# ScalarE copies out of the shared PSUM banks in the half-by-half FFN norm and first FFN step: order of the two tile copies, and the waits before the operand-sum copies

A Trainium2 kernel in raw Bass, reviewed for correctness before it was run.

## The reference

~~~python
import math
import jax, jax.numpy as jnp
from jax import lax
import numpy as np
D_MODEL = 1024
BATCH = 1
SEQ = 1024
DEPTH = 2
HEAD_DIM = 64
GRID_W = 64
RMS_EPS = 1e-6
NEG = -1e30
A_HEADS = 8
B_HEADS = 8
DILATED_BRANCHES = ((128, 1), (512, 4), (2048, 16))
WIN_BLOCK = 128
NA_ROWS = 8
NA_COLS = 16
C_HEADS = 16
Q_LORA = 384
KV_LORA = 128
QK_NOPE = 64
QK_ROPE = 32
V_DIM = 64
ROPE_THETA = 10000.0
Q_BLOCK = 128
T5_BUCKETS = 32
T5_MAX_DIST = 1024
T5_HEADS = max(A_HEADS, C_HEADS)
D_FF = -(-8 * D_MODEL // (3 * 256)) * 256
N_EVEN = (DEPTH + 1) // 2
N_ODD = DEPTH // 2
kernel_name = "hybrid_dilated_natten_mla_encoder"
def rmsnorm(x, g):
    xf = x.astype(jnp.float32)
    y = xf * lax.rsqrt(jnp.mean(xf * xf, axis=-1, keepdims=True) + RMS_EPS)
    return (y * g.astype(jnp.float32)).astype(x.dtype)
def t5_bucket(rel):
    half = T5_BUCKETS // 2
    max_exact = half // 2
    n = jnp.abs(rel)
    nf = jnp.maximum(n, max_exact).astype(jnp.float32)
    large = max_exact + (jnp.log(nf / max_exact) / math.log(T5_MAX_DIST / max_exact)
                         * (half - max_exact)).astype(jnp.int32)
    large = jnp.minimum(large, half - 1)
    return jnp.where(rel > 0, half, 0) + jnp.where(n < max_exact, n, large)
def t5_bias(t5_table, rel, n_heads):
    return t5_table[:, :n_heads].T[:, t5_bucket(rel)].astype(jnp.float32)
def dilated_branch(q, k, v, t5_table, window, dil):
    B, S, H, D = q.shape
    side = window // (2 * dil)
    L = S // dil
    nb = -(-L // WIN_BLOCK)
    Lp = nb * WIN_BLOCK
    span = WIN_BLOCK + 2 * side
    def to_sub(a):
        return a.reshape(B, L, dil, H, D).transpose(0, 2, 1, 3, 4)
    qs = jnp.pad(to_sub(q), ((0, 0), (0, 0), (0, Lp - L), (0, 0), (0, 0)))
    qs = qs.reshape(B, dil, nb, WIN_BLOCK, H, D)
    kv_pad = ((0, 0), (0, 0), (side, Lp - L + side), (0, 0), (0, 0))
    ks = jnp.pad(to_sub(k), kv_pad)
    vs = jnp.pad(to_sub(v), kv_pad)
    idx = jnp.arange(nb)[:, None] * WIN_BLOCK + jnp.arange(span)[None, :]
    kb = ks[:, :, idx]
    vb = vs[:, :, idx]
    s = jnp.einsum('brnqhd,brnkhd->brnhqk', qs, kb).astype(jnp.float32) * (D ** -0.5)
    j = jnp.arange(span)[None, :] - side - jnp.arange(WIN_BLOCK)[:, None]
    mk = idx - side
    valid = (jnp.abs(j) <= side)[None] & ((mk >= 0) & (mk < L))[:, None, :]
    s = s + t5_bias(t5_table, j * dil, H)[None, None, None]
    s = jnp.where(valid[None, None, :, None], s, NEG)
    m = jnp.max(s, axis=-1, keepdims=True)
    p = jnp.exp(s - m)
    den = jnp.sum(p, axis=-1, keepdims=True)
    o = jnp.einsum('brnhqk,brnkhd->brnqhd', (p / den).astype(v.dtype), vb)
    lse = (m + jnp.log(den))[..., 0]
    o = o.reshape(B, dil, Lp, H, D)[:, :, :L].transpose(0, 2, 1, 3, 4).reshape(B, S, H, D)
    lse = lse.transpose(0, 1, 2, 4, 3).reshape(B, dil, Lp, H)[:, :, :L]
    lse = lse.transpose(0, 2, 1, 3).reshape(B, S, H)
    return o, lse
def dilated_mixture(q, k, v, t5_table):
    outs, lses = [], []
    for window, dil in DILATED_BRANCHES:
        o, l = dilated_branch(q, k, v, t5_table, window, dil)
        outs.append(o)
        lses.append(l)
    w = jax.nn.softmax(jnp.stack(lses, axis=0), axis=0)
    o = jnp.sum(w[..., None] * jnp.stack(outs, axis=0).astype(jnp.float32), axis=0)
    return o.astype(q.dtype)
def neighbourhood_attention(q, k, v, rpb):
    B, S, H, D = q.shape
    rows = S // GRID_W
    kr = min(NA_ROWS, rows)
    kc = NA_COLS
    qg = q.reshape(B, rows, GRID_W, H, D)
    kg = k.reshape(B, rows, GRID_W, H, D)
    vg = v.reshape(B, rows, GRID_W, H, D)
    r = jnp.arange(rows)
    r0 = jnp.clip(r - kr // 2, 0, rows - kr)
    row_idx = r0[:, None] + jnp.arange(kr)[None, :]
    kb = kg[:, row_idx]
    vb = vg[:, row_idx]
    c = jnp.arange(GRID_W)
    c0 = jnp.clip(c - kc // 2, 0, GRID_W - kc)
    col_ok = (c[None, :] >= c0[:, None]) & (c[None, :] < c0[:, None] + kc)
    s = jnp.einsum('brqhd,brkwhd->bhrqkw', qg, kb).astype(jnp.float32) * (D ** -0.5)
    roff = row_idx - r[:, None] + (NA_ROWS - 1)
    coff = jnp.clip(c[None, :] - c[:, None] + (NA_COLS - 1), 0, 2 * NA_COLS - 2)
    bias = rpb[:, roff[:, None, :, None], coff[None, :, None, :]]
    s = s + bias[None].astype(jnp.float32)
    s = jnp.where(col_ok[:, None, :], s, NEG)
    sh = s.shape
    p = jax.nn.softmax(s.reshape(sh[:4] + (kr * GRID_W,)), axis=-1).reshape(sh)
    o = jnp.einsum('bhrqkw,brkwhd->brqhd', p.astype(v.dtype), vb)
    return o.reshape(B, S, H, D)
def even_mixer(h, w_in, rpb, w_out, t5_table):
    B, S, _ = h.shape
    proj = h @ w_in
    a_part = proj[..., :3 * A_HEADS * HEAD_DIM]
    b_part = proj[..., 3 * A_HEADS * HEAD_DIM:]
    qa, ka, va = [t.reshape(B, S, A_HEADS, HEAD_DIM) for t in jnp.split(a_part, 3, axis=-1)]
    qb, kb, vb = [t.reshape(B, S, B_HEADS, HEAD_DIM) for t in jnp.split(b_part, 3, axis=-1)]
    oa = dilated_mixture(qa, ka, va, t5_table)
    ob = neighbourhood_attention(qb, kb, vb, rpb)
    o = jnp.concatenate([oa.reshape(B, S, -1), ob.reshape(B, S, -1)], axis=-1)
    return o @ w_out
def rotate(x, cos, sin):
    half = x.shape[-1] // 2
    x1, x2 = x[..., :half], x[..., half:]
    return jnp.concatenate([x1 * cos - x2 * sin, x1 * sin + x2 * cos], axis=-1)
def mla_mixer(h, w_in, q_norm, w_uq, kv_norm, w_uk, w_uv, w_out, t5_table):
    B, S, _ = h.shape
    H = C_HEADS
    proj = h @ w_in
    cq = rmsnorm(proj[..., :Q_LORA], q_norm)
    ckv = rmsnorm(proj[..., Q_LORA:Q_LORA + KV_LORA], kv_norm)
    kr = proj[..., Q_LORA + KV_LORA:]
    pos = jnp.arange(S, dtype=jnp.float32)
    freqs = ROPE_THETA ** (-jnp.arange(0, QK_ROPE, 2, dtype=jnp.float32) / QK_ROPE)
    ang = pos[:, None] * freqs[None, :]
    cos = jnp.cos(ang).astype(h.dtype)
    sin = jnp.sin(ang).astype(h.dtype)
    q = (cq @ w_uq).reshape(B, S, H, QK_NOPE + QK_ROPE)
    q_nope = q[..., :QK_NOPE]
    q_rope = rotate(q[..., QK_NOPE:], cos[None, :, None], sin[None, :, None])
    k_rope = rotate(kr, cos[None], sin[None])
    k_nope = (ckv @ w_uk).reshape(B, S, H, QK_NOPE)
    v = (ckv @ w_uv).reshape(B, S, H, V_DIM)
    scale = (QK_NOPE + QK_ROPE) ** -0.5
    nb = S // Q_BLOCK
    qn_blocks = q_nope.reshape(B, nb, Q_BLOCK, H, QK_NOPE).transpose(1, 0, 2, 3, 4)
    qr_blocks = q_rope.reshape(B, nb, Q_BLOCK, H, QK_ROPE).transpose(1, 0, 2, 3, 4)
    kpos = jnp.arange(S)
    def block(args):
        qn, qr, i = args
        s = (jnp.einsum('bqhd,bkhd->bhqk', qn, k_nope)
             + jnp.einsum('bqhd,bkd->bhqk', qr, k_rope)).astype(jnp.float32) * scale
        qpos = i * Q_BLOCK + jnp.arange(Q_BLOCK)
        s = s + t5_bias(t5_table, kpos[None, :] - qpos[:, None], H)[None]
        p = jax.nn.softmax(s, axis=-1)
        return jnp.einsum('bhqk,bkhd->bqhd', p.astype(v.dtype), v)
    o = lax.map(block, (qn_blocks, qr_blocks, jnp.arange(nb)))
    o = o.transpose(1, 0, 2, 3, 4).reshape(B, S, H * V_DIM)
    return o @ w_out
def swiglu(h, w_gate, w_up, w_down):
    return (jax.nn.silu(h @ w_gate) * (h @ w_up)) @ w_down
def setup_inputs(seed: int = 0) -> dict:
    key = jax.random.key(seed)
    ks = jax.random.split(key, 20)
    f32 = jnp.float32
    def w(k, shape, fan_in):
        return jax.random.normal(k, shape, f32) * (fan_in ** -0.5)
    def gain(k, shape):
        return 1.0 + 0.01 * jax.random.normal(k, shape, f32)
    mix_a_b = (A_HEADS + B_HEADS) * HEAD_DIM
    return {
        "x": jax.random.normal(ks[0], (BATCH, SEQ, D_MODEL), f32),
        "t5_table": 0.1 * jax.random.normal(ks[1], (T5_BUCKETS, T5_HEADS), f32),
        "attn_norm": gain(ks[2], (DEPTH, D_MODEL)),
        "ffn_norm": gain(ks[3], (DEPTH, D_MODEL)),
        "even_w_in": w(ks[4], (N_EVEN, D_MODEL, 3 * mix_a_b), D_MODEL),
        "na_rpb": 0.1 * jax.random.normal(ks[5], (N_EVEN, B_HEADS, 2 * NA_ROWS - 1, 2 * NA_COLS - 1), f32),
        "even_w_out": w(ks[6], (N_EVEN, mix_a_b, D_MODEL), mix_a_b),
        "odd_w_in": w(ks[7], (N_ODD, D_MODEL, Q_LORA + KV_LORA + QK_ROPE), D_MODEL),
        "mla_q_norm": gain(ks[8], (N_ODD, Q_LORA)),
        "mla_w_uq": w(ks[9], (N_ODD, Q_LORA, C_HEADS * (QK_NOPE + QK_ROPE)), Q_LORA),
        "mla_kv_norm": gain(ks[10], (N_ODD, KV_LORA)),
        "mla_w_uk": w(ks[11], (N_ODD, KV_LORA, C_HEADS * QK_NOPE), KV_LORA),
        "mla_w_uv": w(ks[12], (N_ODD, KV_LORA, C_HEADS * V_DIM), KV_LORA),
        "odd_w_out": w(ks[13], (N_ODD, C_HEADS * V_DIM, D_MODEL), C_HEADS * V_DIM),
        "ffn_w_gate": w(ks[14], (DEPTH, D_MODEL, D_FF), D_MODEL),
        "ffn_w_up": w(ks[15], (DEPTH, D_MODEL, D_FF), D_MODEL),
        "ffn_w_down": w(ks[16], (DEPTH, D_FF, D_MODEL), D_FF),
        "final_norm": gain(ks[17], (D_MODEL,)),
    }
def reference(x, t5_table, attn_norm, ffn_norm, even_w_in, na_rpb, even_w_out,
              odd_w_in, mla_q_norm, mla_w_uq, mla_kv_norm, mla_w_uk, mla_w_uv, odd_w_out,
              ffn_w_gate, ffn_w_up, ffn_w_down, final_norm):
    for layer in range(DEPTH):
        h = rmsnorm(x, attn_norm[layer])
        if layer % 2 == 0:
            i = layer // 2
            x = x + even_mixer(h, even_w_in[i], na_rpb[i], even_w_out[i], t5_table)
        else:
            i = layer // 2
            x = x + mla_mixer(h, odd_w_in[i], mla_q_norm[i], mla_w_uq[i], mla_kv_norm[i],
                              mla_w_uk[i], mla_w_uv[i], odd_w_out[i], t5_table)
        h = rmsnorm(x, ffn_norm[layer])
        x = x + swiglu(h, ffn_w_gate[layer], ffn_w_up[layer], ffn_w_down[layer])
    return rmsnorm(x, final_norm)
_drawn_inputs = setup_inputs
def setup_inputs(seed=0):
    import zlib
    import numpy as np
    out = dict(_drawn_inputs(seed))
    spreads = {}
    factors = {'t5_table': 4.676,
     'attn_norm': 8.0,
     'ffn_norm': 5.646,
     'na_rpb': 4.706,
     'mla_q_norm': 8.0,
     'mla_kv_norm': 8.0,
     'final_norm': 5.748}
    for name, (base, spread) in spreads.items():
        noise = np.random.default_rng([zlib.crc32(name.encode()), seed]).standard_normal(out[name].shape)
        drawn = base * np.exp(spread * noise) if base else spread * noise
        out[name] = __import__('jax').numpy.asarray(drawn.astype(out[name].dtype))
    for name, factor in factors.items():
        out[name] = (out[name] * factor).astype(out[name].dtype)
    return out
~~~

## The kernel before

This version failed with a data race:

~~~text
PsumBankConflict: PSUM bank conflict (core 0): DVE READ(psD) and the earlier Activation READ(psD) both use PSUM bank 4, partitions 0-31, and nothing orders them: the earlier instruction is Activation instruction #569 and engine DVE is only synchronized with Activation instructions through #568. Two engines may not access one 2048-byte PSUM bank within the same 32-partition quadrant at the same time, reads included and whether or not their bytes overlap (here partitions 0-127 on Activation and 0-127 on DVE): the bank is one single-ported RAM per partition and the hardware does not arbitrate. On trn2 the NEFF runs to completion and NRT reports TRAINIUM_NC_ERROR_TYPE_PSUM_COLLISION (NRT_EXEC_COMPLETED_WITH_ERR, code 1004), a colliding read can return corrupted data and a colliding Activation or DVE write is mostly dropped; measured for every pairing of a PE write, an Activation read or write and a DVE read or write in one block, clean across quadrants and across banks. Order the two with a semaphore wait, or put them on different banks. (neuron-cc's scheduler fences such pairs, in a pass concourse does not run; Tile serializes the accesses to each PSUM bank.)
Prior Instruction I-15317 : ACT Activation out=[dt.float32@times_f1_set:[[4096, 128], [1, 512]]] in=[dt.float32@psD_set:[[2048, 128], [1, 512]], 0, 1, 0] func=ActivationFunctionType.Copy  update:S[s_cp]++1
[cut]
~~~

Parts that the change does not touch are left out, as marked.

~~~python
from contextlib import ExitStack
import concourse.bass as bass
from concourse import mybir
F32 = mybir.dt.float32
F32R = mybir.dt.float32r
ALU = mybir.AluOpType
ACT = mybir.ActivationFunctionType
P = 128
SEQ = 1024
DM = 1024
KT = DM // P
HALF = SEQ // 2
QB = SEQ // P
HD = 64
DFF = 2816
NA_PAIRS = 4
NC_PAIRS = 8
A_COLS = 3 * 8 * HD
QT, KVT, ROPE = 3, 1, 32
UQ = HD + ROPE
C_SCALE = float(UQ) ** -0.5
EPS = 1e-6
GRID = 64
NROW = 14
PADW = 128
BIG = 3.0e38
TW = SEQ + SEQ - P
REL = 2 * SEQ
NSTEP = 2 * QB
PAIRS = 8
TILES = PAIRS * NSTEP
GROUPS = TILES // 2
NFF = DFF // (2 * P)
NSB = 3
TB_0 = NSB * SEQ
OFF_B = TB_0 + 2 * TW
SIN = TB_0 + 2 * TW
ONEHOT, T5E, VREL, PADT = 0, 2 * SEQ, 4 * SEQ, 6 * SEQ
RESULTS = ((1, 1), (0, 0), (0, 1), (1, 0))
B22, T1, T2, T3, T4, B11, B21 = range(7)
TIMES = (B11, T2, T1, T3, B21, B22, T4)
BLOCKS = {"gate": (4, 5, 0, 1), "up": (0, 1, 2, 3), "down": (2, 3, 4, 5)}
UNITS = 18
FIRST_RESULTS = ((0, 0), (1, 0), (0, 1), (1, 1))
LO, HI = 0, 1
# ... lines 46 to 55 left out
NORM = {"sq": 8, "sqm": 7, "ms": 2, "sr": 2, "rr": 2, "nt": 16, "nh": 16, "nl": 16}
NORM_F = {"sq": 16, "sqm": 14, "ms": 2, "sr": 2, "rr": 2, "nt": 16, "cp": 16, "tt": 16, "nh": 32, "nl": 32}
EARLY = {"proj_0": (0, 1, 2, 3, 4, 5, 6), "proj_1": (0, 1, 2, 3, 4, 5, 6)}
LATE = {"proj_0": (7,), "proj_1": (7,)}
BACK = {"proj_0": ((0, 1, 2, 3), (4, 5, 6, 7)), "proj_1": ((0, 1, 2, 3), (4, 5, 6, 7))}
PROJ = {"st0": 8, "st1": 8, "whi": 16, "ws": 16, "sc": 16, "xa": 16,
        "xr0": 1, "xr1": 1}
LOOP = {"sb0": 2, "sb1": 2, "sb2": 2, "sb3": 2, "sb4": 2, "sb5": 2, "whi": UNITS, "ws": UNITS, "sm": 8, "pu": 14,
        "post": 14, "pc": 2, "sl": 4, "pr": 4, "ah": 4, "al": 4, "dn": 16, "xa": 16}
FFN = times(NFF - 1, LOOP)
# ... lines 66 to 68 left out
PHASES = [
# ... lines 70 to 84 left out
PRIME = {"al": 8, "ws": 20, "sc": 20, "sqm": 2, "dn": 16, "sl": 8, "pr": 8, "xa": 16, "pu": 20, "post": 14, "pc": 4, "sm": 8}
DMAS = {"pk", "st0", "st1", "sb0", "sb1", "sb2", "sb3", "sb4", "sb5", "ol0", "ol1", "xr0", "xr1", "cs", "yo0", "yo1"}
# ... lines 87 to 93 left out
BASE = count_bases()
# ... lines 95 to 104 left out
ORDER_C = (2, 0, 3, 1, 4, 5, 6, 7)
STEPS_C = {5: 2, 6: 0, 7: 3, 8: 1, 9: 4, 11: 5, 13: 6, 15: 7}
PLAIN_C, ROTARY_C, FIRST_C = (0, 1, 4, 5), (2, 3), (2, 3, 4)
# ... lines 108 to 112 left out
FIRST_EVEN, KEPT_EVEN = (0, 2, 4, 1, 3, 5), (0, 2, 1, 3)
# ... lines 114 to 134 left out
def build(nc, x, t5, gains, w_even, rpb, w_even_out, w_odd, w_uq, w_uk, w_uv, w_odd_out, w_gate, w_up,
          w_down, eye, flip, onehot, cos, sin, mask_b, out):
    ctx = ExitStack()
    with ctx:
        def sb(name, shape, dt):
            return ctx.enter_context(nc.sbuf_tensor(name, shape, dt))
# ... lines 141 to 151 left out
        with ExitStack() as shared:
            def sh(name, shape, dt):
                return shared.enter_context(nc.sbuf_tensor(name, shape, dt))
# ... lines 155 to 168 left out
        W = sb("W", [P, 2, 2, KT * P], F32R)
        with nc.sbuf_tensor("xin", [P, KT, SEQ], F32) as xin:
# ... lines 171 to 178 left out
        PT = pt[:, :].rearrange("p (s k u q) -> p s k u q", s=2, k=QB, u=3)
# ... lines 180 to 184 left out
        psS = [ctx.enter_context(nc.psum_tensor(f"psS{b}", [P, SEQ], F32)) for b in range(2)]
        psD_all = ctx.enter_context(nc.psum_tensor("psD", [P, 4 * HALF], F32))
# ... lines 187 to 197 left out
        def bank(part, n):
            return banks[part][n % 3]
        def kept_row(j, h):
            if h == 0:
                return times_f[T1 if j < 4 else T2][:, j % 4, LO, :]
# ... lines 203 to 205 left out
        park = nc.dram_tensor("park", (P, KT * SEQ), F32, kind="Internal").ap()
        heads = nc.dram_tensor("heads", (DM, SEQ), F32, kind="Internal").ap()
        rel_a = nc.dram_tensor("rel_a", (8, REL), F32, kind="Internal").ap()
        rel_c = nc.dram_tensor("rel_c", (16, REL), F32, kind="Internal").ap()
        offs = nc.dram_tensor("offs", (8 * 15, PADW), F32, kind="Internal").ap()
# ... lines 211 to 216 left out
        S = {k: ctx.enter_context(nc.semaphore("s_" + k)) for k in names}
# ... lines 218 to 782 left out
                        mm = pe.matmul(o, whalf(m % 2, 1, k), h_of(0, k, h), start=False, stop=n == len(ks) - 1)
                    mm.then_inc(S["sc"], 1)
                with pe.Fori(0, 4, 1) as it:
                    for n in range(2):
                        column(n, 0, it, 2)
                for m in range(KT):
                    column(m, 1, 0, 0)
                    if m == 0:
                        mean_of_half(norm, 0)
            def mean_of_half(norm, h):
                pe.wait_ge(S["sqm"], at(norm, "sqm", 7 * (h + 1)))
                if h:
                    pe.wait_ge(S["sr"], at(norm, "sr", 1))
                pe.matmul(psD[3], ones[:, :], rstd[:, h * HALF:(h + 1) * HALF], start=True, stop=True)\
                    .then_inc(S["ms"], 1)
            def first_step(ph, norm):
                pe.wait_ge(S["nl"], at(norm, "nl", 8))
                for u in range(16):
                    h, i, kh = u // 8, u // 2 % 4, u % 2
                    part, e = ("gate", "up")[i % 2], 2 * h + i // 2
                    pe.wait_ge(S["ws"], at(ph, "ws", u + 1))
                    if kh == 0:
                        if h == 0 and i == 2:
                            pe.wait_ge(S["xa"], at(norm, "xa", 0))
                        if h == 1:
                            sem = "pr" if i % 2 else "sl"
                            pe.wait_ge(S[sem], at(ph, sem, (2 if i == 1 else 1) if i % 2 else i // 2 + 1))
                    for k in range(KT // 2):
                        if u in (8, 9):
                            pe.wait_ge(S["nl"], at(norm, "nl", 8 + 4 * kh + k + 1))
                        mm = multiply(first_banks[part][e], u, k, plain_operand(4 * kh, h), kh == 0, kh == 1)
                    mm.then_inc(S["pu"], 1)
                    if u == 0:
                        mean_of_half(norm, 1)
            def multiply(o, u, k, b, first=True, last=True):
                w = slice(k * P, (k + 1) * P)
                hi, lo = times_r[b][:, k, HI, :], times_r[b][:, k, LO, :]
                pe.matmul(o, unit(u, 0)[:, w], hi, start=first and k == 0, stop=False)
                pe.matmul(o, unit(u, 0)[:, w], lo, start=False, stop=False)
                return pe.matmul(o, unit(u, 1)[:, w], hi, start=False, stop=last and k == KT // 2 - 1)
            def matrix(ph, part, it, o, post, pc, freed, norm=None):
                for n, b in enumerate(TIMES):
                    pe.wait_ge(S["ws"], at(ph, "ws", o + n + 1, it, UNITS))
                    if n in freed:
                        sem, count, per = freed[n]
                        pe.wait_ge(S[sem], at(ph, sem, count, it, per))
                    if n == 1 and norm:
                        pe.wait_ge(S["nl"], at(norm, "nl", 28))
                    if n == 3:
                        pe.wait_ge(S["pc"], at(ph, "pc", pc, it, 2))
                    if n in (4, 5):
                        pe.wait_ge(S["post"], at(ph, "post", post + n - 3, it, 14))
                    for k in range(KT // 2):
                        mm = multiply(bank(part, n), o + n, k, b)
                    mm.then_inc(S["pu"], 1)
            def down(ph, it, o):
                pe.wait_ge(S["al"], at(ph, "al", 4, it, 4))
                for d in range(4):
                    pe.wait_ge(S["ws"], at(ph, "ws", o + d + 1, it, UNITS))
                    for n in range(4 * d, 4 * d + 4):
                        pe.wait_ge(S["xa"], at(ph, "xa", n - 1, it, 16))
                        c = slice(n % 2 * HALF, (n % 2 + 1) * HALF)
                        for f in range(2):
                            w = slice(f * 2 * P + n // 2 % 2 * P, f * 2 * P + (n // 2 % 2 + 1) * P)
                            hi, lo = unit(o + d, 0)[:, w], unit(o + d, 1)[:, w]
                            pe.matmul(psD[2 + n % 2], hi, act[:, f, 0, c], start=f == 0, stop=False)
                            pe.matmul(psD[2 + n % 2], hi, act[:, f, 1, c], start=False, stop=False)
                            mm = pe.matmul(psD[2 + n % 2], lo, act[:, f, 0, c], start=False, stop=f == 1)
                        mm.then_inc(S["dn"], 1)
            def ffn(ph, norm):
                first_step(ph, norm)
                with pe.Fori(0, NFF - 1, 1) as it:
                    matrix(ph, "gate", it, 16, 0, 1, {0: ("sl", 4, 4), 1: ("pr", 3, 4), 6: ("sl", 5, 4)}, norm)
                    down(ph, it, 23)
                    matrix(ph, "up", it, 27, 7, 2, {0: ("pr", 4, 4), 6: ("pr", 5, 4)})
                down(ph, NFF - 1, 16)
            proj("proj_0", 0, "norm_f0")
            ffn("ffn_0", "norm_f0")
            pe.wait_ge(S["xa"], at("norm_a1", "xa", 0))
            mean_of_rows("norm_a1", psD[0:2])
            for h in range(2):
                for c in range(2):
                    if h == 0:
                        pe.wait_ge(S["ws"], at("latent", "ws", c + 1))
                    mm = product(psS[c], h, range(KT), lambda s, k, c=c: whalf(c, s, k), h_of,
                                 "norm_a1" if c == 0 else None)
                    if h == 1:
                        mm.then_inc(S["sc"], 1)
            for c in range(2, 5):
                pe.wait_ge(S["ws"], at("latent", "ws", c + 1))
                pe.wait_ge(S["raw"], at("latent", "raw", c - 1))
                for h in range(2):
                    mm = product(psS[c % 2], h, range(KT),
                                 lambda s, k, c=c: whalf(c % 3, s, k, P if c < 4 else ROPE), h_of)
                mm.then_inc(S["sc"], 1)
            mean_square("latent", [QT, KVT])
            def c_product(pair, n):
                kind, h = n // 2, n % 2
                if n == 2:
                    pe.wait_ge(S["ws"], at("attn_c", "ws", 2 * pair + 2))
                if pair:
                    if n == 2:
                        pe.wait_ge(S["v_lo"], 2 * (PAIRS + pair))
                    elif n in (0, 1):
                        pe.wait_ge(S["r_rot"], 2 * pair + n + 1)
                    elif n == 7:
                        pe.wait_ge(S["v_row"], 2 * (PAIRS + pair) + 1)
                    else:
                        pe.wait_ge(S["ev_lo"], left_c(pair, {3: 0, 4: 1, 5: 4, 6: 5}[n]))
                elif kind == 0:
                    pe.wait_ge(S["nl"], at("latent", "nl", 8))
                    pe.wait_ge(S["kr_lo"], at("latent", "kr_lo", 1))
                elif kind == 1:
                    pe.wait_ge(S["nl"], at("latent", "nl", 2 * QT))
                ks, off = ((3,), 2 * QT * P) if kind == 0 else ((3,), 2 * QT * P + P) if kind == 3 else \
                    (range(QT), QT * P if kind == 1 else 0)
                o = c_bank(pair, n)
                for i, k in enumerate(ks):
                    j = 0 if kind in (0, 3) else k
                    hi, lo = whalf(pair % 2, 0, j, off=off), whalf(pair % 2, 1, j, off=off)
                    pe.matmul(o, hi, h_of(0, k, h), start=i == 0, stop=False)
                    pe.matmul(o, hi, h_of(1, k, h), start=False, stop=False)
                    mm = pe.matmul(o, lo, h_of(0, k, h), start=False, stop=i == len(ks) - 1)
                mm.then_inc(S["prod"], 1)
            def c_operands(h):
                qh, ql, kh, kl = latent_ops(h)
                return [(qh, kh), (qh, kl), (ql, kh)]
            for n in ORDER_C:
                c_product(0, n)
            for t in range(-1, TILES + 3):
                pair, step = t // NSTEP, t % NSTEP
                if 2 <= t < TILES + 2:
                    turn_scores(TILES, t - 2, window_c)
                if t + 1 < TILES:
                    nxt = (t + 1) // NSTEP
                    if (t + 1) % NSTEP == 0:
                        if t < 0:
                            pe.wait_ge(S["kr_in"], 160)
                            pe.wait_ge(S["ev2"], 16 * 16)
                            pe.wait_ge(S["ev0"], free_c(0, 5))
                        else:
                            pe.wait_ge(S["ev0"], 16 * landed_c(nxt + 1)[0])
                            pe.wait_ge(S["ev1"], 16 * (landed_c(nxt)[1] + 8))
                    elif t == 0:
                        pe.wait_ge(S["ev_lo"], left_c(0, 5))
                    elif t == 3:
                        pe.wait_ge(S["ev0"], 16 * landed_c(1)[0])
                    elif (t + 1) % NSTEP == 4:
                        pe.wait_ge(S["ev1"], 16 * landed_c(nxt + 1)[1])
                    scores(TILES, t + 1, window_c, c_operands)
                if t >= 4 and t % 2 == 0:
                    values(TILES, (t - 4) // 2, window_c)
                if step in (2, 3) and 0 <= pair < PAIRS:
                    turn_v(TILES, pair, step - 2)
                if filler_c(t):
                    c_product(*filler_c(t))
            proj("proj_1", TILES, "norm_f1")
            ffn("ffn_1", "norm_f1")
            pe.wait_ge(S["xa"], at("last", "xa", 0))
            mean_of_rows("last", psD[0:2])
        @block.scalar
        def _(sc):
            def square(ph, u, src):
                sc.wait_ge(S["sqm"], at(ph, "sqm", u - 1))
                sc.activation(row[:, (u % 2) * HALF:(u % 2 + 1) * HALF], src, ACT.Square)\
                    .then_inc(S["sq"], 1)
            def root(ph, n, u, h, width):
                sc.wait_ge(S["sqm"], at(ph, "sqm", u))
                sc.activation(rstd[:, h * HALF:(h + 1) * HALF], psD[h][:, :], ACT.Sqrt,
                              bias=eps[:, 0:1], scale=1.0 / width).then_inc(S["sr"], 1)
            def keep_hi(ph, u, j, h):
                sc.wait_ge(S["nt"], at(ph, "nt", u + 1))
                sc.activation(hT[:, 0, j, h * HALF:(h + 1) * HALF], psD[2 + u % 2][:, :], ACT.Copy)\
                    .then_inc(S["nh"], 1)
            def squares_of_rows(ph, final):
                for j in range(KT):
                    sc.wait_ge(S["xa"], at(ph, "xa", final(j)))
                    if j >= 3:
                        sc.wait_ge(S["sqm"], at(ph, "sqm", j - 2))
                    to = rstd[:, :] if j == 0 else sq_t[:, j % 2, :]
                    sc.activation(to, x3[:, j, :], ACT.Square).then_inc(S["sq"], 1)
            def roots(ph, to):
                for h in range(2):
                    sc.wait_ge(S["ms"], at(ph, "ms", h + 1))
                    sc.activation(rstd[:, h * HALF:(h + 1) * HALF], to[h][:, :], ACT.Sqrt,
                                  bias=eps[:, 0:1], scale=1.0 / DM).then_inc(S["sr"], 1)
            def square_half(ph, j, h):
                sc.wait_ge(S["xa"], at(ph, "xa", KT * h + j - 2 * KT + 1))
                if j >= 3:
                    sc.wait_ge(S["sqm"], at(ph, "sqm", 7 * h + j - 2))
                elif j:
                    sc.wait_ge(S["sqm"], at(ph, "sqm", 7 * h))
                to = rstd[:, h * HALF:(h + 1) * HALF] if j == 0 else sums[:, j % 2, :]
                sc.activation(to, x3[:, j, h * HALF:(h + 1) * HALF], ACT.Square).then_inc(S["sq"], 1)
            def root_half(ph, h):
                sc.wait_ge(S["ms"], at(ph, "ms", h + 1))
                sc.activation(rstd[:, h * HALF:(h + 1) * HALF], psD[3], ACT.Sqrt, bias=eps[:, 0:1], scale=1.0 / DM)\
                    .then_inc(S["sr"], 1)
            def keep_tile(ph, j, h):
                sc.wait_ge(S["nt"], at(ph, "nt", KT * h + j + 1))
                sc.activation(times_r[plain_operand(j, h)][:, j % 4, HI, :], psD[j % 2], ACT.Copy).then_inc(S["nh"], 1)
                sc.activation(kept_row(j, h), psD[j % 2], ACT.Copy).then_inc(S["cp"], 1)
            def keep_sums_hi(ph, k):
                for n, (i, b) in enumerate(((T1, psD[0]), (T2, psD[1]), (T4, psD[3]))):
                    sc.wait_ge(S["tt"], at(ph, "tt", 4 * k + (1, 2, 4)[n]))
                    sc.activation(times_r[i][:, k, HI, :], b, ACT.Copy).then_inc(S["nh"], 1)
            def keep_last_hi(ph, ff):
                sc.wait_ge(S["pu"], at(ff, "pu", 15))
                for k in range(KT // 2):
                    sc.activation(times_r[T3][:, k, HI, :], mid[:, k, :], ACT.Copy).then_inc(S["nh"], 1)
            sc.wait_ge(S["setup"], 4)
            sc.dma_start(xT[0:33, ONEHOT:ONEHOT + REL], onehot[:, :]).then_inc(S["toh"], 16)
            sc.dma_start(xT[0:32, T5E:T5E + 16], t5[:, :]).then_inc(S["toh"], 16)
            sc.dma_start(xT[0:120, PADT + 48:PADT + 79], rpb[:, :]).then_inc(S["rpb_in"], 16)
            sc.dma_start(gain[:, :], gains[:, :]).then_inc(S["const"], 16)
            sc.dma_start(flip_t[:, :], flip[:, :]).then_inc(S["const"], 16)
            sc.dma_start(eye_t[:, :], eye[:, :]).then_inc(S["const"], 16)
            for j in range(KT):
                sc.wait_ge(S[f"xl{j}"], 16)
                if j >= 3:
                    sc.wait_ge(S["a_add"], j - 2)
                sc.activation(squares[j], xin[:, j, :], ACT.Square).then_inc(S["a_sq"], 1)
            for h in range(2):
                sc.wait_ge(S["a_ms"], h + 1)
                sc.activation(rstd[:, h * HALF:(h + 1) * HALF], psD[h][:, :], ACT.Sqrt,
                              bias=eps[:, 0:1], scale=1.0 / DM).then_inc(S["sr"], 1)
            sc.wait_ge(S["tv"], 2)
            for c in range(4):
                sc.activation(xT[32:48, VREL + c * HALF:VREL + (c + 1) * HALF],
                              psS[c // 2][0:16, (c % 2) * HALF:(c % 2 + 1) * HALF], ACT.Copy).then_inc(S["tc"], 1)
            for h in range(2):
                for j in range(KT):
                    keep_hi("norm_a0", KT * h + j, j, h)
            def exp_scores(t0, t, window):
                sc.wait_ge(S["biased"], t0 + t + 1)
                s = score(t)[:, 0:window(t)[1]]
                sc.activation(s, s, ACT.Exp, bias=mneg[:, t % 4:t % 4 + 1], scale=-1.0,
                              accum_out=den[:, t % 4:t % 4 + 1]).then_inc(S["exped"], 1)
            def keep_p_hi(t0, t, window):
                nt = window(t)[1] // P
                cut = (nt + 1) // 2
                if t >= 3:
                    sc.wait_ge(S["pv"], t0 // 2 + (t - 3) // 2 + 1)
                for b, (j0, j1) in enumerate(((0, cut), (cut, nt))):
                    sc.wait_ge(S["turned"], 2 * (t0 + t) + b + 1)
                    sc.activation(PT[:, 0, j0:j1, t % 3, :], blocks(psT[b][:, 0:(j1 - j0) * P]), ACT.Copy)\
                        .then_inc(S["p_hi"], 1)
            def keep_o_lo(t0, g):
                sc.wait_ge(S["pv"], t0 // 2 + g + 1)
                if g:
                    sc.wait_ge(S["o_sum"], t0 // 2 + g)
                sc.activation(o_lo[:, :], ps_o[HD:P, 0:256], ACT.Copy).then_inc(S["o_lo"], 1)
            def keep_v_row(t0, pair, h, bank):
                n = t0 // 8 + 2 * pair + h
                if pair:
                    sc.wait_ge(S["v_turn"], n - 1)
                sc.activation(row[:, h * HALF:(h + 1) * HALF], bank, ACT.Copy).then_inc(S["v_row"], 1)
            def keep_v_hi(t0, pair, h):
                n = t0 // 8 + 2 * pair + h
                sc.wait_ge(S["v_turn"], n + 1)
                if t0 or pair:
                    sc.wait_ge(S["pv"], t0 // 2 + 8 * pair)
                sc.activation(vv[:, 4 * h:4 * h + 4, :, 0:HD],
                              ps_p[:, :].rearrange("p (k e d) -> p k e d", k=4, e=2), ACT.Copy).then_inc(S["v_hi"], 1)
            def even_evict(pair, n):
                c, h = n // 2, n % 2
                cols, o = slice(h * HALF, (h + 1) * HALF), even_bank(pair, n)
                sc.wait_ge(S["prod"], done_even(pair, n))
                if c == 2:
                    sc.wait_ge(S["ev1"], 16 * 12 * (pair + 1))
                    keep_v_row(0, pair, h, o)
                    return
                sc.wait_ge(S[f"ev{h}"], 16 * (12 * pair + (8 if c else 0)))
                to = split_buf(n)[:, 0, :]
                if c == 0:
                    sc.activation(to, o, ACT.Copy).then_inc(S["ev_hi"], 1)
                else:
                    sc.activation(flipped(to), blocks(o), ACT.Copy, scale=HD ** -0.5).then_inc(S["ev_hi"], 1)
            for n in KEPT_EVEN + (4, 5):
                even_evict(0, n)
            for t in range(TILES + 5):
                pair, step = t // NSTEP, t % NSTEP
                if t and filler_even(t - 1) and filler_even(t - 1)[2]:
                    even_evict(*filler_even(t - 1)[0:2])
                if step in (3, 4) and pair < PAIRS:
                    keep_v_hi(0, pair, step - 3)
                if 2 <= t < TILES + 2:
                    keep_p_hi(0, t - 2, window_even)
                if t >= 5 and t % 2 == 1:
                    keep_o_lo(0, (t - 5) // 2)
                if t < TILES:
                    exp_scores(0, t, window_even)
            def gather_heads(ph, t0):
                late = LATE[ph]
                for b in range(2):
                    sc.wait_ge(S[f"od{b}"], 16 * (t0 + TILES) // 4)
                sc.wait_ge(S["p_lo"], 2 * (t0 + TILES))
                for j in late:
                    sc.dma_start(hT[:, 1, j, :].bitcast(F32), heads[j * P:(j + 1) * P, :])\
                        .then_inc(S["ol1"], 16)
                for b in range(2):
                    sc.dma_start(x3[:, 4 * b:4 * b + 4, :],
                                 (x if ph == "proj_0" else park)[:, 4 * b * SEQ:(4 * b + 4) * SEQ]
                                 .rearrange("p (j t) -> p j t", j=4))\
                        .then_inc(S[f"xr{b}"], 16)
                for j in BACK[ph][1]:
                    if j not in late:
                        sc.wait_ge(S["ol0"], at(ph, "ol0", len(EARLY[ph])))
                    elif j == late[0]:
                        sc.wait_ge(S["ol1"], at(ph, "ol1", len(late)))
                    sc.activation(hT[:, 0, j, :], hT[:, 1, j, :].bitcast(F32), ACT.Copy).then_inc(S["nh"], 1)
            def copy_first(ph, part, it, o, post):
                sc.wait_ge(S["pu"], at(ph, "pu", o + 1, it, 14))
                sc.wait_ge(S["post"], at(ph, "post", post - 16, it, 14))
                sc.activation(m_1, bank(part, 0), ACT.Copy).then_inc(S["pc"], 1)
            def gate(ph, it, o, al):
                sc.wait_ge(S["al"], at(ph, "al", al, it, 4))
                copy_first(ph, "gate", it, o, o - 2)
                for e, (f, h) in enumerate(RESULTS):
                    sc.wait_ge(S["post"], at(ph, "post", o - 16 + e + 4, it, 14))
                    sc.activation(gated(f, h), bank("gate", 3 + e), ACT.Silu).then_inc(S["sl"], 1)
            def up(ph, it, o, ah):
                copy_first(ph, "up", it, o, o - 2)
                for e, (f, h) in enumerate(RESULTS):
                    sc.wait_ge(S["pr"], at(ph, "pr", ah + e + 1, it, 4))
                    sc.activation(act[:, f, 0, h * HALF:(h + 1) * HALF], gated(f, h), ACT.Copy).then_inc(S["ah"], 1)
            def ffn(ph, norm):
                with sc.Fori(0, NFF - 1, 1) as it:
                    sc.wait_ge(S["nl"], at(norm, "nl", 32))
                    gate(ph, it, 16, 4)
                    up(ph, it, 23, 4)
            def silu_first(ph, e):
                f, h = FIRST_RESULTS[e]
                sc.wait_ge(S["pu"], at(ph, "pu", 8 * h + 4 * f + 2))
                sc.activation(gated(f, h), first_banks["gate"][e], ACT.Silu).then_inc(S["sl"], 1)
            def act_hi_first(ph, e):
                f, h = FIRST_RESULTS[e]
                sc.wait_ge(S["pr"], at(ph, "pr", e + 1))
                sc.activation(act[:, f, HI - 1, h * HALF:(h + 1) * HALF], gated(f, h), ACT.Copy).then_inc(S["ah"], 1)
            def norm_and_first_step(ph, ff):
                for j in range(KT):
                    square_half(ph, j, 0)
                for m in range(KT):
                    square_half(ph, m, 1)
                    if m == 0:
                        root_half(ph, 0)
                    if 2 <= m < 6:
                        keep_tile(ph, 2 * m - 4, 0)
                        keep_tile(ph, 2 * m - 3, 0)
                root_half(ph, 1)
                for j in range(KT):
                    keep_tile(ph, j, 1)
                    if j == 3:
                        silu_first(ff, 0)
                act_hi_first(ff, 0)
                silu_first(ff, 1)
                keep_sums_hi(ph, 0)
                act_hi_first(ff, 1)
                keep_sums_hi(ph, 1)
                silu_first(ff, 2)
                keep_sums_hi(ph, 2)
                keep_sums_hi(ph, 3)
                act_hi_first(ff, 2)
                silu_first(ff, 3)
                keep_last_hi(ph, ff)
                act_hi_first(ff, 3)
            gather_heads("proj_0", 0)
            norm_and_first_step("norm_f0", "ffn_0")
            ffn("ffn_0", "norm_f0")
            squares_of_rows("norm_a1", lambda j: 2 * j + 2 - 2 * KT)
            sc.dma_start(park[:, :], xT[:, :]).then_inc(S["pk"], 16)
            roots("norm_a1", psD[0:2])
            for h in range(2):
                for j in range(KT):
                    keep_hi("norm_a1", KT * h + j, j, h)
            sc.wait_ge(S["pk"], at("norm_a1", "pk", 1))
            sc.wait_ge(S["nl"], at("norm_a1", "nl", 16))
            for c in range(5):
                sc.wait_ge(S["sc"], at("latent", "sc", c + 1))
                sc.activation(x3[:, c, :], psS[c % 2][:, :], ACT.Copy).then_inc(S["raw"], 1)
            sc.wait_ge(S["raw"], at("latent", "raw", 5))
            for u in range(2 * QT):
                square("latent", u, x3[:, u % QT, u // QT * HALF:(u // QT + 1) * HALF])
                if u % QT == QT - 1:
                    root("latent", u // QT, u + 1, u // QT, QT * P)
            for h in range(2):
                square("latent", 2 * QT + h, x3[:, QT, h * HALF:(h + 1) * HALF])
            for h in range(2):
                for v in range(h * QT, (h + 1) * QT):
                    keep_hi("latent", v, v % QT, h)
                sc.wait_ge(S["nt"], at("latent", "nt", QT * (h + 1)))
                root("latent", 2 + h, 2 * QT + 1 + h, h, KVT * P)
            for h in range(2):
                keep_hi("latent", 2 * QT + h, QT, h)
            sc.wait_ge(S["rp"], at("latent", "rp", 4))
            sc.activation(latent_ops(0)[2][HD:UQ, :], psS[0][0:ROPE, :], ACT.Copy).then_inc(S["kr_hi"], 1)
            def c_evict(pair, n):
                kind, h, o = n // 2, n % 2, c_bank(pair, n)
                if kind == 1:
                    sc.wait_ge(S["r_rot"], 2 * pair + h + 1)
                else:
                    sc.wait_ge(S["prod"], done_c(pair, n))
                if kind == 3:
                    sc.wait_ge(S["ev1"], 16 * landed_c(pair + 1)[1])
                    keep_v_row(TILES, pair, h, o)
# ... lines 1188 to 1192 left out
                if kind == 0:
                    sc.activation(to, o, ACT.Copy).then_inc(S["ev_hi"], 1)
                elif kind == 1:
                    sc.activation(flipped(to), blocks(rstd[:, h * HALF:(h + 1) * HALF]), ACT.Copy)\
                        .then_inc(S["ev_hi"], 1)
                else:
                    sc.activation(flipped(to), blocks(o), ACT.Copy, scale=C_SCALE).then_inc(S["ev_hi"], 1)
            for n in ORDER_C:
                c_evict(0, n)
# ... lines 1202 to 1221 left out
        def _(ve):
# ... lines 1223 to 1276 left out
            def scaled_half(ph, j, h, g):
                u = KT * h + j
                if j >= 2:
                    ve.wait_ge(S["cp"], at(ph, "cp", u - 1))
                ve.scalar_tensor_tensor(psD[j % 2], x3[:, j, h * HALF:(h + 1) * HALF], gain[:, g + j:g + j + 1], psD[2],
                                        ALU.mult, ALU.mult).then_inc(S["nt"], 1)
# ... lines 1283 to 1287 left out
            def times_sums(ph, k):
                b11, b21 = kept_row(k, 0), kept_row(k + 4, 0)
                b12, b22 = kept_row(k, 1), kept_row(k + 4, 1)
                for n, (to, a, b, seen) in enumerate(((psD[0], b12, b11, 0), (psD[1], b22, psD[0], 1),
                                                      (mid[:, k, :], b22, b12, 0), (psD[3], b21, psD[1], 2))):
                    if seen:
                        ve.wait_ge(S["tt"], at(ph, "tt", 4 * k + seen))
                    ve.tensor_tensor(to, a, b, ALU.subtract).then_inc(S["tt"], 1)
                for n, (i, b) in enumerate(((T1, psD[0]), (T2, psD[1]), (T4, psD[3]))):
                    ve.wait_ge(S["nh"], at(ph, "nh", 17 + 3 * k + n))
                    if n == 2:
                        ve.wait_ge(S["tt"], at(ph, "tt", 4 * k + 4))
                    ve.tensor_tensor(times_r[i][:, k, LO, :], b, times_r[i][:, k, HI, :].bitcast(F32), ALU.subtract)\
                        .then_inc(S["nl"], 1)
# ... lines 1302 to 1317 left out
            def norm_and_first_step(ph, ff, g):
# ... lines 1319 to 1324 left out
                gate_first(ff, 0)
                ve.wait_ge(S["cp"], at(ph, "cp", 16))
                times_sums(ph, 0)
                act_lo_first(ff, 0)
# ... lines 1329 to 1589 left out
def shape_tables(np):
# ... lines 1591 to 1601 left out
    cos = np.tile(np.cos(ang), (P // 16, 1)).astype(np.float32)
    sin = np.tile(np.concatenate([-np.sin(ang), np.sin(ang)]), (P // ROPE, 1)).astype(np.float32)
# ... lines 1604 to 1617 left out
def kernel(x, t5_table, attn_norm, ffn_norm, even_w_in, na_rpb, even_w_out, odd_w_in, mla_q_norm, mla_w_uq,
# ... lines 1619 to 1633 left out
    for name, a in arrays.items():
        a = _np.ascontiguousarray(a)
        ins[f"in_{name}"] = a
        args.append(nc.dram_tensor(f"in_{name}", a.shape, _mybir.dt.from_np(a.dtype), kind="ExternalInput").ap())
    args.append(nc.dram_tensor("out_0", (P, KT * SEQ), F32, kind="ExternalOutput").ap())
# ... lines 1639 to 1642 left out
~~~

## The change

In the FFN norm, VectorE leaves each scaled tile in one of two PSUM banks. ScalarE takes a rounded high part and an exact fp32 copy from it, and VectorE then subtracts to get the low part. The change puts the exact copy first, so the `nh` increment that VectorE awaits comes from ScalarE's last read of the bank. It also holds ScalarE's copies of the Winograd operand sums until VectorE has finished the later sums that read the same banks. The values computed stay the same; only ScalarE's order and waits change.

~~~diff
--- before.py
+++ after.py
@@ -979,13 +979,13 @@
                 sc.activation(rstd[:, h * HALF:(h + 1) * HALF], psD[3], ACT.Sqrt, bias=eps[:, 0:1], scale=1.0 / DM)\
                     .then_inc(S["sr"], 1)
             def keep_tile(ph, j, h):
                 sc.wait_ge(S["nt"], at(ph, "nt", KT * h + j + 1))
+                sc.activation(kept_row(j, h), psD[j % 2], ACT.Copy).then_inc(S["cp"], 1)
                 sc.activation(times_r[plain_operand(j, h)][:, j % 4, HI, :], psD[j % 2], ACT.Copy).then_inc(S["nh"], 1)
-                sc.activation(kept_row(j, h), psD[j % 2], ACT.Copy).then_inc(S["cp"], 1)
             def keep_sums_hi(ph, k):
                 for n, (i, b) in enumerate(((T1, psD[0]), (T2, psD[1]), (T4, psD[3]))):
-                    sc.wait_ge(S["tt"], at(ph, "tt", 4 * k + (1, 2, 4)[n]))
+                    sc.wait_ge(S["tt"], at(ph, "tt", 4 * k + (2, 4, 4)[n]))
                     sc.activation(times_r[i][:, k, HI, :], b, ACT.Copy).then_inc(S["nh"], 1)
             def keep_last_hi(ph, ff):
                 sc.wait_ge(S["pu"], at(ff, "pu", 15))
                 for k in range(KT // 2):
~~~

## The check

The check is the build for the chip, then a run in the instruction-level simulator with its race detector on. The run must end, and the outputs must be finite and agree with the reference within bounds. The ways it can end:

A. it passes
B. a data race: two accesses to the same memory (SBUF, PSUM or DRAM) that nothing orders, a PSUM bank conflict among them
C. a semaphore race: a wait that different increments can meet, or an increment or clear that is not ordered with a wait and can change what the wait sees
D. deadlock or hang: instructions wait on each other for ever, whether the build finds the cycle, the simulator stops, or the run times out
E. NaN or inf turns up in an output or on the way
F. wrong values: finite, but they differ from the reference by more than the check allows
G. a read of memory that was never written or still holds another tile's data, or an access out of bounds
H. the build refuses the kernel: no space, an operand or instruction that the hardware rules do not allow, or a check of the builder such as low-precision accumulation
I. the chip stops the program with an error

## The review, before the run

**The reported conflict.** ScalarE #569 is the `cp` copy of `psD[0]`. VectorE was synchronized only through #568, the `nh` copy, and then read the same bank. With the swap, `keep_tile` issues `cp` first and `nh` second. VectorE's low-part read waits for `nh`, and ScalarE completes in order, so that wait now covers both ScalarE reads.

**Does the swap open a hole for `cp` waiters?** This is the first suspicion, because `cp` no longer marks ScalarE's last read.
- `scaled_half` waits `at(ph, "cp", u - 1)` before overwriting `psD[j % 2]`. Tile u-2's `nh` copy may still be running when that count arrives.
- VectorE must already have issued tile u-2's low-part subtraction, which reads that bank and waits for `nh` u-1. Overwriting earlier would destroy its input, so program order closes this.
- For h=1 and j=0,1 there is no `cp` wait. The low parts of tiles 6 and 7 of half 0 close it the same way, and they now cover those tiles' `cp` reads too.
- Before `times_sums(ph, 0)`, `cp` 16 leaves tile 15's `nh` copy of `psD[1]` possibly open. The second sum writes `psD[1]`, but tile 15's low part has already waited for `nh` 16. `psD[0]` is safe because tile 14's `nh` precedes tile 15's `cp`.

**Operand sums.** Per k, VectorE does:
- tt1: write `psD[0]`;
- tt2: read `psD[0]`, write `psD[1]`;
- tt3: write `mid`, SBUF only;
- tt4: read `psD[1]`, write `psD[3]`.

The old waits (1, 2, 4) let ScalarE read `psD[0]` beside tt2 and `psD[1]` beside tt4. The Trainium skill's PSUM page counts read against read on one bank and quadrant as a collision. The new waits (2, 4, 4) fall after the last sum that reads each bank.

The LO subtractions wait for `nh` 17+3k+n. While VectorE reads `psD[0]`, ScalarE can only be on `psD[1]` or `psD[3]`, and so on along the chain. The next k's writes follow those LO reads in program order.

**Deadlock.** All four sums issue before VectorE's first `nh` wait in `times_sums`, and their inner waits are only on `tt` itself. Waiting for 2 or 4 instead of 1 or 2 closes no cycle. `keep_tile` still depends only on `nt`.

**Counts.** `cp` 16 and `tt` 4×4=16 are unchanged. `nh` is 16+12+4=32, matching `NORM_F`. Each semaphore keeps its producer and order.

**`psD[3]`.** `mean_of_half(norm, 1)` waits for `sr` 1. The `psD[3]` sum comes after the second root, which VectorE must see through `sr` to build the second scale.

**Handover to the main loop.** `matrix` waits for `nl` 28 at n=1, which covers every LO read of `psD[0]`, `psD[1]` and `psD[3]`. T3 is covered by ScalarE's `nl` 32 wait before the copy that raises `pc`. `down` waits for `al` 4 before writing `psD[2]` and `psD[3]`.

**T3 reuse.** `keep_last_hi` waits for `pu` 15, after u=14, the last use of half 1's first four tiles.

**SBUF kept rows.** For half 0 they sit in the LO slots of T1 and T2. VectorE overwrites those only after its own sums have read them. ScalarE writes only HI slots in `keep_sums_hi`. Half 1's location is not shown.

**Numerics and legality.** Operands and dtypes are the same. Each VectorE instruction shown has at most one PSUM input, and PSUM writes are fp32.

**Least trust.** The previous run stopped early in the first FFN norm, so the rest of the first step and everything after it did not run there. The VectorE half is partly hidden, as are `first_banks` and half 1's `kept_row`. A further ScalarE/VectorE bank overlap there would be the likeliest failure.

Chances: A 0.68, B 0.16, C 0.02, D 0.04, E 0.01, F 0.06, G 0.01, H 0.01, I 0.01.

Forecast: A.

## The result

The version failed with a data race.

~~~text
RaceCondition: Single-core race (core 0)
WRITE(psD) without proper synchronization with prior op READ(psD) which is DVE instruction #838, but this WRITE is only synchronized with DVE instructions through #836.
Prior Instruction I-18935 : DVE TensorTensor wait:S[s_nh]>=21 out=[dt.float32r@times_r5_set:[[4096, 128], [1, 512]]] in=[dt.float32@psD_set:[[2048, 128], [1, 512]], dt.float32@times_r5_set+512:[[4096, 128], [1, 512]]] op=AluOpType.subtract  update:S[s_nl]++1
Current Instruction I-18942 : DVE TensorScalarPtr wait:S[s_cp]>=1 out=[dt.float32@psD_set:[[2048, 128], [1, 512]]] in=[dt.float32@xT_set+2048:[[8192, 128], [1, 512]], dt.float32@gain_set+18:[[44, 128], [1, 1]], dt.float32@psD_set+1024:[[2048, 128], [1, 512]]] op0=AluOpType.mult reverse0=False op1=AluOpType.mult reverse1=False apply_transpose=False is_tensor_scalar_addr=False is_scalar_tensor_tensor=True is_tensor_tensor_scan=False negate_second_output=False  update:S[s_nt]++1
~~~

## The repair

A later version passed the same check. Against the failing version:

~~~diff
--- before.py
+++ after.py
@@ -1271,31 +1271,33 @@
                     ve.wait_ge(S["sqm"], at(ph, "sqm", 7 * h + j - 1))
                 ve.tensor_tensor(acc, acc, sums[:, j % 2, :], ALU.add).then_inc(S["sqm"], 1)
             def reciprocal_half(ph, h):
                 ve.wait_ge(S["sr"], at(ph, "sr", h + 1))
                 ve.reciprocal(psD[2], rstd[:, h * HALF:(h + 1) * HALF]).then_inc(S["rr"], 1)
                 ve.wait_ge(S["rr"], at(ph, "rr", h + 1))
             def scaled_half(ph, j, h, g):
                 u = KT * h + j
                 if j >= 2:
-                    ve.wait_ge(S["cp"], at(ph, "cp", u - 1))
+                    ve.wait_ge(S["nl"], at(ph, "nl", u - 1))
                 ve.scalar_tensor_tensor(psD[j % 2], x3[:, j, h * HALF:(h + 1) * HALF], gain[:, g + j:g + j + 1], psD[2],
                                         ALU.mult, ALU.mult).then_inc(S["nt"], 1)
             def tile_lo(ph, j, h):
                 i = plain_operand(j, h)
                 ve.wait_ge(S["nh"], at(ph, "nh", KT * h + j + 1))
                 ve.tensor_tensor(times_r[i][:, j % 4, LO, :], psD[j % 2], times_r[i][:, j % 4, HI, :].bitcast(F32),
                                  ALU.subtract).then_inc(S["nl"], 1)
             def times_sums(ph, k):
                 b11, b21 = kept_row(k, 0), kept_row(k + 4, 0)
                 b12, b22 = kept_row(k, 1), kept_row(k + 4, 1)
                 for n, (to, a, b, seen) in enumerate(((psD[0], b12, b11, 0), (psD[1], b22, psD[0], 1),
                                                       (mid[:, k, :], b22, b12, 0), (psD[3], b21, psD[1], 2))):
+                    if n != 2:
+                        ve.wait_ge(S["nl"], at(ph, "nl", 16 + 3 * k - (2, 1, 0, 0)[n] + (k == 0 and n < 2)))
                     if seen:
                         ve.wait_ge(S["tt"], at(ph, "tt", 4 * k + seen))
                     ve.tensor_tensor(to, a, b, ALU.subtract).then_inc(S["tt"], 1)
                 for n, (i, b) in enumerate(((T1, psD[0]), (T2, psD[1]), (T4, psD[3]))):
                     ve.wait_ge(S["nh"], at(ph, "nh", 17 + 3 * k + n))
                     if n == 2:
                         ve.wait_ge(S["tt"], at(ph, "tt", 4 * k + 4))
                     ve.tensor_tensor(times_r[i][:, k, LO, :], b, times_r[i][:, k, HI, :].bitcast(F32), ALU.subtract)\
                         .then_inc(S["nl"], 1)
~~~

## Which parts matter

Each of these was run through the same check:

- only the part of the repair at lines 1280 to 1280 (from `ve.wait_ge(S["cp"], at(ph, "cp", u - 1))`) of the failing version: failed with a data race, as before
- only the part of the repair at lines 1293 to 1293 (from `if seen:`) of the failing version: failed with a data race, as before

## Why

**The fault.** `scaled_half` writes `psD[j % 2]` after waiting only for `cp`:

`ve.wait_ge(S["cp"], at(ph, "cp", u - 1))`

The same bank has another reader from two tiles earlier, on VectorE itself. `tile_lo` reads `psD[j % 2]` and raises `nl`. No wait makes the new write follow that read's completion. Both instructions are on one engine and in program order, but the check does not count program order as completion.

**Matching the message.**
- The current instruction reads `xT_set+2048`, which is `x3[:, 2, ...]` of the first half. It waits `S[s_cp]>=1`, so u = 2, and it writes `psD[0]`. It is tile 2's `scaled_half` in `norm_f0`.
- The prior instruction waits `S[s_nh]>=21`, writes `times_r5` (B11) and raises `nl`. `norm_a0` raised `nh` 16 times and `gather_heads` 4 times, so 21 is the first increment of this phase. It is tile 0's `tile_lo`, reading `psD[0]`.

**Why "only through #836".** `cp` 1 comes from ScalarE's exact copy of tile 0. That copy comes after `sc.wait_ge(S["nt"], at(ph, "nt", KT * h + j + 1))`, so it proves only that tile 0's `scalar_tensor_tensor` finished. The `nh` wait inside `tile_lo` goes back to that same `nt` increment. So #836 should be tile 0's write. The low-part read is #838, past anything a wait has proved. #837 is probably tile 1's write, but the VectorE sequence is partly left out.

**Relation to the change.** The swap in `keep_tile` did its job: VectorE's read #838 no longer meets an unordered ScalarE read. The race that came next is not the swap's doing. The previous version had the same `cp` wait, which could not cover `tile_lo` under either copy order, and it stopped earlier at the bank conflict. The run ended at tile 2, so it did not exercise the changed `tt` waits. The passing version contains them.

**The repair, line 1280.** The wait becomes `ve.wait_ge(S["nl"], at(ph, "nl", u - 1))`. For u = 2 that is `nl` 1, raised by #838 on completion. That low part had itself waited for `nh` u-1, and ScalarE now raises `nh` after both of its copies. One wait therefore covers all three readers.

Tiles with j = 0, 1 of the second half need no wait here. PE waits `nl` 8 at the head of `first_step`, before `mean_of_half(norm, 1)`. From there `ms` leads to `sr`, which `reciprocal_half` awaits.

**The repair, inserted at 1293.** This is the same hazard in `times_sums`, whose sums overwrite banks that earlier low parts read.
- For k = 0 the waits are `nl` 15 and 16: tile 14's read of `psD[0]` and tile 15's read of `psD[1]`.
- For k = 1 they are 17, 18 and 19: the three low parts of k = 0, on `psD[0]`, `psD[1]` and `psD[3]`.
- At k = 0, n = 3 the wait for 16 repeats the one at n = 1 and adds nothing.

**What the part runs decide.** Line 1280 alone and the insertion alone each failed with a data race, so both are needed. Their messages are not printed. With the insertion alone, the race above should remain. With line 1280 alone, the race should fall in `times_sums`; exactly where is not settled. Both parts add real completion order and do not merely silence the check.

## On a chip

Nothing shown proves harm on a chip. The Trainium skill's VectorE page measures stale data without a semaphore for a same-engine read after a write, and says the drain between operations is no data-visibility fence; this case is a write after a read, for which it gives no measurement. The only established objection is the checker's.

## The review in hindsight

The forecast of A was wrong. The review reached the exact place and stopped one reader short. "Overwriting earlier would destroy its input, so program order closes this" is sound for ScalarE's `nh` copy, because tile u-2's low part waits for `nh` u-1 before it. It never asks whether the low part's own read of the bank has completed, and nothing proves that.

The same gap came back in "The low parts of tiles 6 and 7 of half 0 close it the same way" and "The next k's writes follow those LO reads in program order." The second is a hazard that the other half of the repair guards, for k above 0. The first verdict is safe, but for VectorE's own reads the order comes from PE's `nl` 8 wait through `ms` and `sr`, which the review did not use.

The printed code warned against this. VectorE waits for its own increments in `ve.wait_ge(S["tt"], at(ph, "tt", 4 * k + seen))`, so for a read after a write the kernel does not take same-engine order as completion. Following `cp` back through `nt` would have ended at tile 0's write, before `tile_lo`. No printed VectorE wait in `scaled_half` or `times_sums` names `nl`.

The analysis of the ScalarE swap was right: the reported conflict did not recur. The 0.16 given to B was placed on a ScalarE/VectorE overlap, not on VectorE against itself.

## What to carry to other kernels

When a buffer is written again, list every reader of its old contents, including those on the writing engine, and find for each the wait that proves it completed. Off TensorE, this check treats an earlier compute instruction on the same engine as unordered until a semaphore chain leads back to it or to a later one, or the engine executes an explicit drain. To see what a wait proves, follow it to the increment and then to what that instruction, and those before it on its engine, had waited for. A run that stops at its first race says nothing about the reuse of the same bank a few instructions later.
